# A change to a kernel

A Trainium2 kernel in Tile. Each change is traced through the code before it is run; then its result is given, and at the end why.

## The inputs

From the reference program:

~~~python
D_MODEL = 1024
BATCH = 1
SEQ = 512
DEPTH = 2
DA_HEADS = 4
DA_QK_DIM = 64
DA_V_DIM = 2 * DA_QK_DIM
DA_ROT_DIM = DA_QK_DIM // 4
ROPE_THETA = 500000.0
Q_BLOCK = 128
RET_HEADS = 4
RET_QK_DIM = 32
RET_V_DIM = 2 * RET_QK_DIM
RET_THETA = 10000.0
RET_CHUNK = 128
POOL_GROUPS = 4
POOL_DIM = 64
POOL_WINDOWS = (2, 4, 8, 16)
DA_WIDTH = DA_HEADS * DA_V_DIM
RET_WIDTH = RET_HEADS * RET_V_DIM
POOL_WIDTH = POOL_GROUPS * POOL_DIM
MIX_WIDTH = DA_WIDTH + RET_WIDTH + POOL_WIDTH
SPLIT_SIZES = (DA_HEADS * 2 * DA_QK_DIM, DA_HEADS * 2 * DA_QK_DIM, DA_WIDTH,
               RET_HEADS * RET_QK_DIM, RET_HEADS * RET_QK_DIM, RET_WIDTH, RET_WIDTH,
               POOL_WIDTH)
IN_WIDTH = 2560
D_FF = 2816
CONV_WIDTH = 3
EPS = 1e-6
HEAD_DIM = 64
N_HEADS_TOTAL = D_MODEL // HEAD_DIM
N_SB_HEADS = N_HEADS_TOTAL // 4
DIL_GROUPS = ((128, 1), (512, 4), (2048, 16))
N_DIL_GROUPS = len(DIL_GROUPS)
HEADS_PER_GROUP = (N_HEADS_TOTAL - N_SB_HEADS) // N_DIL_GROUPS
def setup_inputs(seed=0):
    out = dict(first_inputs(seed))
    for name, value in second_inputs(seed + 1).items():
        if name != "x":
            out[name + "_2"] = value
    return out
def setup_inputs(seed=0):
    import zlib
    import numpy as np
    out = dict(_drawn_inputs(seed))
    spreads = {}
    factors = {'norm_ffn1_2': 4.159, 'norm_mix_2': 3.731, 'norm_ffn2_2': 4.237}
    for name, (base, spread) in spreads.items():
        noise = np.random.default_rng([zlib.crc32(name.encode()), seed]).standard_normal(out[name].shape)
        drawn = base * np.exp(spread * noise) if base else spread * noise
        out[name] = __import__('jax').numpy.asarray(drawn.astype(out[name].dtype))
    for name, factor in factors.items():
        out[name] = (out[name] * factor).astype(out[name].dtype)
    return out
~~~

## The kernel

This version passes the check below. Parts that the changes do not touch are left out, as marked.

~~~python
import math
from contextlib import ExitStack
import ml_dtypes
import numpy as np
import concourse.bass as bass
import concourse.tile as tile
from concourse import mybir
from concourse._compat import with_exitstack
F32 = mybir.dt.float32
F32R = mybir.dt.float32r
BF = mybir.dt.bfloat16
AF = mybir.ActivationFunctionType
OP = mybir.AluOpType
AX = mybir.AxisListType.X
L = 2
D = 1024
T = 512
NT = T // 128
KD = D // 128
# ... lines 20 to 23 left out
CHUNK = 1024
# ... lines 25 to 28 left out
class Stream:
# ... lines 30 to 32 left out
        self.specs, self.raw, self.parts = [], {}, {}
# ... lines 34 to 38 left out
            t = self.raw_pool.tile([128, CHUNK], F32, name="wraw")
# ... lines 40 to 42 left out
    def split_ahead(self):
        while self.split < len(self.specs) and self.split - self.oldest < self.n_split:
            self.load_ahead()
            t = self.raw.pop(self.split)
            hi = self.split_pool.tile([128, CHUNK], F32R, name="whi")
            lo = self.split_pool.tile([128, CHUNK], F32R, name="wlo")
# ... lines 49 to 53 left out
    def take(self):
# ... lines 55 to 57 left out
        return i, self.parts[i]
    def release(self, i):
        self.done.add(i)
        del self.parts[i]
        while self.oldest in self.done:
# ... lines 63 to 65 left out
class Block:
    def __init__(self, tc, ctx, a, out):
        self.tc, self.nc, self.a, self.out = tc, tc.nc, a, out
        pool = lambda name, bufs=1, **kw: ctx.enter_context(tc.tile_pool(name=name, bufs=bufs, **kw))
        self.const = pool("const")
        self.keep = pool("keep")
        self.small = pool("small", 4)
        self.gains = pool("gains", 2)
        self.sq = pool("sq", 1)
        raw, parts = pool("wraw", 3), pool("wparts", 4)
        self.psum = pool("psum", 4, space=bass.MemoryType.PSUM)
        ctx.enter_context(tc.manual_schedule())
        self.st = Stream(self.nc, raw, parts, 3, 4)
        self.bg, self.credit = [], 0.0
        self.pending, self.clock = [], 0.0
        self.dense_tag = "a"
        self.n_half = 4
    def tick(self, ns):
        self.clock += ns
        while self.pending and self.pending[0][0] <= self.clock:
            self.pending.pop(0)[2]()
        self.credit += ns
        while self.bg and self.credit > 0:
            try:
                self.credit -= next(self.bg[0])
            except StopIteration:
# ... lines 92 to 97 stand in the diff
                pass
        self.credit = 0.0
    def bank(self, tag, name):
        return self.psum.tile([128, 512], F32, name=name, tag=tag)
    def flip(self):
        self.dense_tag = "b" if self.dense_tag == "a" else "a"
    def split_to(self, hi, lo, src, copy_from=None):
        self.nc.scalar.activation(hi, src, AF.Copy)
        self.nc.vector.tensor_sub(lo, src, hi.bitcast(F32))
    def rstd(self, out, ss, n):
        w = ss.shape[-1]
        self.nc.gpsimd.tensor_scalar(out, ss, 1.0 / n, EPS, op0=OP.mult, op1=OP.add)
        self.nc.gpsimd.tensor_tensor(out, out, self.mhalf[:, :w], op=OP.pow)
    def load_gain(self, src):
        g = self.gains.tile([128, D], F32, name="gain")
        self.nc.sync.dma_start(g, bass.AP(tensor=src.tensor, offset=src.offset, ap=[[0, 128], [1, D]]))
        return g
    def mm3a(self, ps, w, h, first, last):
        mm = self.nc.tensor.matmul
        mm(ps, w[0], h[0], start=first, stop=False)
        mm(ps, w[0], h[1], start=False, stop=False)
        mm(ps, w[1], h[0], start=False, stop=last)
    def mm3b(self, ps, h, w, first, last):
        mm = self.nc.tensor.matmul
        mm(ps, h[0], w[0], start=first, stop=False)
        mm(ps, h[0], w[1], start=False, stop=False)
        mm(ps, h[1], w[0], start=False, stop=last)
    def square_sum(self, acc, src, scale=1.0):
        s = self.sq.tile([128, 512], BF, name="sqs")
        self.nc.scalar.activation(s, src, AF.Square, scale=scale, accum_out=acc)
    def x_ready(self, t, n, ss):
        self.square_sum(ss[:, n:n + 1], self.X[:, t, n * 512:(n + 1) * 512])
    def new_h(self):
        self.H = (self.keep.tile([128, KD, T], F32R, name="h_hi"), self.keep.tile([128, KD, T], F32R, name="h_lo"))
    def x_rstd(self, ss):
        r = self.small.tile([128, 2], F32, name="rs")
# ... lines 134 to 136 left out
    def scaled_rows(self, t, r, gain):
        parts = []
        for n in range(2):
            xn = self.small.tile([128, 512], F32, name="xn", bufs=4)
# ... lines 141 to 144 left out
    def to_h(self, t, parts, tag):
        nc = self.nc
        for n in range(2):
            p = self.psum.tile([128, 4, 128], F32, name="ph", tag=tag)
            for j in range(4):
                nc.tensor.transpose(p[:, j, :], parts[n][:, j * 128:(j + 1) * 128], self.ident)
            hi = self.H[0][:, 4 * n:4 * n + 4, t * 128:(t + 1) * 128]
            lo = self.H[1][:, 4 * n:4 * n + 4, t * 128:(t + 1) * 128]
# ... lines 153 to 162 left out
    def fm(self, evacs, halves=False):
        tag = self.dense_tag
        blocks = []
        n = self.n_half if halves else 0
        if halves and n < len(evacs):
            self.fm(evacs[:n], True)
            return self.fm(evacs[n:])
        groups = [evacs] if halves else [[e] for e in evacs]
        for group in groups:
            got = []
            for e in group:
                if not halves:
                    got.append((self.st.take(), self.bank(tag, "pa"), e))
            if halves:
                for h in range(2):
                    self.flush(2 * h + 1)
                    for j, e in enumerate(group):
                        if h == 0:
                            got.append((self.st.take(), self.bank(tag, "pa"), e))
                        (i, w), ps, _ = got[j]
                        c = slice(h * 256, (h + 1) * 256)
                        self.fm_block(ps, w, c, 256)
                        if h == 1:
                            self.st.release(i)
                            got[j][2](ps)
            else:
                for (i, w), ps, e in got:
                    self.fm_block(ps, w, slice(0, 512), 512)
                    self.st.release(i)
                    e(ps)
# ... lines 193 to 197 left out
    def tm(self, nk, width, rows, evac, tag, tail=0):
        per = CHUNK // width
        n_chunks = nk // per
        head = max(0, n_chunks - tail)
        ps = [self.psum.tile([128, width], F32, name="pb", tag=tag) for _ in range(NT)]
        def one(w, k, t):
            j = k % per
            wk = [x[:, j * width:(j + 1) * width] for x in w]
            self.mm3b(ps[t], rows(k, t), wk, k == 0, k == nk - 1)
            self.tick(MM3 * width / 512)
        for c in range(head):
            i, w = self.st.take()
            for k in range(c * per, (c + 1) * per):
                for t in range(NT):
                    one(w, k, t)
            self.st.release(i)
        if head == n_chunks:
            for t in range(NT):
                evac(t, ps[t])
            return
        got = [self.st.take() for _ in range(head, n_chunks)]
        for t in range(NT):
            for c, (i, w) in enumerate(got):
                for k in range((head + c) * per, (head + c + 1) * per):
                    one(w, k, t)
                if t == NT - 1 and c < 1:
                    self.st.release(i)
            evac(t, ps[t])
        for i, w in got[1:]:
            self.st.release(i)
    def finish(self, nk, rows, gain, scale=None, post=None, final=False):
# ... lines 229 to 231 left out
        first, last = self.dense_tag, ("b" if self.dense_tag == "a" else "a")
        ss = [self.small.tile([128, 2], F32, name=f"ss{t}", tag="ss", bufs=8) for t in range(NT)]
        if post is not None:
            y0 = [None] * NT
            ys = [self.small.tile([128, 4], F32, name=f"ys{t}", tag="ss", bufs=8) for t in range(NT)]
        def part0(t, ps):
            if post is None:
                x = self.X[:, t, :512]
                nc.vector.scalar_tensor_tensor(x, ps, scale, x, op0=OP.mult, op1=OP.add)
# ... lines 241 to 244 left out
        def part1(t, ps):
            if post is None:
                x = self.X[:, t, 512:]
                nc.vector.scalar_tensor_tensor(x, ps, scale, x, op0=OP.mult, op1=OP.add)
# ... lines 249 to 253 left out
            def add():
                for n, src in ((0, y0[t]), (1, ps)):
                    x = self.X[:, t, n * 512:(n + 1) * 512]
                    nc.vector.scalar_tensor_tensor(src, src, ys[t][:, 3:4], post[:, n * 512:(n + 1) * 512],
                                                   op0=OP.mult, op1=OP.mult)
                    nc.vector.tensor_add(x, x, src)
                    if n == 0:
                        self.x_ready(t, 0, ss[t])
                normed(t)
            self.later(1600, t, add)
        def normed(t):
            self.x_ready(t, 1, ss[t])
            r = self.x_rstd(ss[t])
            def rows_of_h():
                parts = self.scaled_rows(t, r, gain)
                if final:
                    for n in range(2):
                        nc.sync.dma_start(self.out[0, t * 128:(t + 1) * 128, n * 512:(n + 1) * 512], parts[n])
# ... lines 272 to 278 stand in the diff
        self.dense_tag = last
        self.n_half = 4
        if final:
            self.flush(NT)
    def begin(self, gain):
        nc = self.nc
        self.new_h()
        for t in range(NT):
            nc.sync.dma_start(self.X[:, t], self.a["x"][0, t * 128:(t + 1) * 128])
        rows = {}
        def chain(t):
            ss = self.small.tile([128, 2], F32, name="ss", tag="ss", bufs=8)
            for n in range(2):
                self.x_ready(t, n, ss)
            rows[t] = self.scaled_rows(t, self.x_rstd(ss), gain)
        def turn(t):
            self.to_h(t, rows.pop(t), "b")
# ... lines 296 to 301 left out
    def mlp(self, conv, next_gain, final, post=None):
        nc = self.nc
        hid = (self.phase.tile([128, KF, T], F32R, name="hid_hi"), self.phase.tile([128, KF, T], F32R, name="hid_lo"))
        acts = {}
        def put(f, h):
            nc.scalar.activation(hid[0][:, f], h, AF.Copy)
            nc.vector.tensor_sub(hid[1][:, f], h, hid[0][:, f].bitcast(F32))
        def swiglu(i, ps):
            f, up = divmod(i, 2)
            if not up:
                g = self.phase.tile([128, 512], F32, name="act", bufs=3)
                nc.scalar.activation(g, ps, AF.Silu)
                acts[f] = g
            else:
                g = acts.pop(f)
                nc.vector.tensor_mul(g, g, ps)
                put(f, g)
        def conv_gelu(i, ps):
            f, val = divmod(i, 2)
            cw, cb = conv
            c = self.phase.tile([128, 512], F32, name="cv", tag="act", bufs=3)
            nc.scalar.activation(c, ps, AF.Identity, bias=cb[:, i:i + 1], scale=cw[:, 2, i:i + 1])
            for j, s in ((1, 1), (0, 2)):
                nc.vector.scalar_tensor_tensor(c[:, s:], ps[:, :T - s], cw[:, j, i:i + 1], c[:, s:],
                                               op0=OP.mult, op1=OP.add)
# ... lines 327 to 329 left out
            else:
                g = acts.pop(f)
# ... lines 332 to 334 left out
        self.fm(e[:4], halves=True)
        self.fm(e[4:])
        self.flip()
        rows = lambda k, t: [x[:, k, t * 128:(t + 1) * 128] for x in hid]
        self.finish(KF, rows, next_gain, scale=0.5, post=post, final=final)
    def mlp1(self, l, next_gain, final):
        nc, a = self.nc, self.a
        cw = self.phase.tile([128, 3, 2 * KF], F32, name="cw")
        cb = self.phase.tile([128, 2 * KF], F32, name="cb")
        nc.sync.dma_start(cw, a["conv_w"][l])
        nc.sync.dma_start(cb, a["conv_b"][l])
        post = a["norm_mlp_post"][l]
        self.mlp((cw, cb), next_gain, final, post)
    def ffn(self, l, next_gain, final):
# ... lines 349 to 354 stand in the diff
        nc.vector.stream_shuffle(sh, ps, mask)
        nc.vector.tensor_mul(out, ps, cos)
        nc.gpsimd.tensor_mul(sh, sh, sin)
        nc.gpsimd.tensor_add(out, out, sh)
    ROPE16 = [i ^ 8 if i < 16 else i for i in range(32)]
    ROPE32 = [i ^ 16 for i in range(32)]
    def fm_parts(self, tag, bufs):
        return [self.phase.tile([128, T], F32R, name=f"{tag}_{s}", tag=tag, bufs=bufs) for s in ("hi", "lo")]
    def load_masks(self):
# ... lines 364 to 443 stand in the diff
        units = [(h, t) for h in range(4) for t in range(NT)]
        e, at, rec, o = {}, {}, {}, {}
        def scores(h, t):
            n = 128 * (t + 1)
            q, k = fm[f"q{h}"], fm[f"k{h}"]
            if t == 0:
                rec[h] = self.small.tile([128, NT, 2], F32, name="rec", bufs=3)
            st = self.small.tile([128, 8], F32, name="st")
            es = []
            for m in range(2):
                p = slice(64 * m, 64 * m + 64)
                ps = self.bank(self.bg_tag, "psc")
                d = ps[:, n - 128:n]
                nc.tensor.matmul(d, self.ident_bf, self.causal_qk, start=True, stop=False, skip_group_check=True)
                nc.tensor.matmul(ps[:, :n], q[p, n - 128:n], k[p, :n], start=False, stop=True, skip_group_check=True)
                nc.vector.reduce_max(st[:, m:m + 1], ps[:, :n], axis=AX, negate=True)
                es.append((ps, self.scratch("e")))
            nc.vector.tensor_scalar(st[:, 2:4], st[:, 0:2], 0.125, None, op0=OP.mult)
            for m in range(2):
                ps, x = es[m]
                nc.scalar.activation(x[:, :n], ps[:, :n], AF.Exp, bias=st[:, 2 + m:3 + m], scale=0.125,
                                     accum_out=st[:, 4 + m:5 + m])
            r = rec[h][:, t]
            nc.vector.reciprocal(r, st[:, 4:6])
            nc.vector.scalar_tensor_tensor(st[:, 6:7], r[:, 1:2], st[:, 4:5], neglam, op0=OP.mult, op1=OP.mult)
            x0, x1 = es[0][1], es[1][1]
            nc.vector.scalar_tensor_tensor(x0[:, :n], x1[:, :n], st[:, 6:7], x0[:, :n], op0=OP.mult, op1=OP.add)
            e[h, t] = x0
        def turn(h, t):
            n = 128 * (t + 1)
            x = e.pop((h, t))
            ps = self.bank(self.bg_tag, "pat")
            for b in range(t + 1):
                nc.tensor.transpose(ps[:, b * 128:(b + 1) * 128], x[:, b * 128:(b + 1) * 128], self.ident)
            y = self.scratch("at")
            nc.scalar.activation(y[:, :n], ps[:, :n], AF.Copy)
            at[h, t] = y
        def values(h, t):
            y = at.pop((h, t))
            if t == 0:
                o[h] = self.psum.tile([128, NT, 128], F32, name="po", tag=self.bg_tag)
            for b in range(t + 1):
# ... lines 486 to 494 stand in the diff
            self.rstd(ms[:, 1], ms[:, 0], 128)
            nc.gpsimd.tensor_mul(x, x, ms[:, 1, :, None].to_broadcast([128, NT, 128]))
            return x
        def store(h, x):
# ... lines 499 to 504 stand in the diff
            if i < len(units):
                scores(*units[i])
                yield 1500
            if 1 <= i <= len(units):
                turn(*units[i - 1])
                yield 1500
            if 2 <= i <= len(units) + 1:
                h, t = units[i - 2]
                values(h, t)
                if t == NT - 1:
                    normed[h] = norm(h)
                yield 1500
            if i >= 4:
                h, t = units[i - 4]
                if t == NT - 1:
                    store(h, normed.pop(h))
                    yield 1000
    def split_scaled(self, dst, ps, col):
# ... lines 523 to 561 stand in the diff
            x = self.scratch("rc").rearrange("p (g d) -> p g d", g=8)
            nc.vector.tensor_add(x, ps, st[:, 1, :, None].to_broadcast([128, 8, 64]))
            s = self.scratch("rsq").rearrange("p (g d) -> p g d", g=8)
# ... lines 565 to 586 stand in the diff
                g = 2 * c + s
# ... lines 588 to 618 stand in the diff
        self.neg_tri, self.neg_ones = tri[:, 0], tri[:, 1]
        rope = ph.tile([128, 2, T], F32, name="rope")
        load(rope, a["c_rope16"])
        nc.scalar.preload_act_table_set("natural_log_exp_and_others")
        v = ph.tile([128, NT, 6, 3, 64], F32, name="v")
        nc.gpsimd.memset(v[:, :, :, 1], 1.0)
        v_sb = ph.tile([128, NT, 256], F32, name="v_sb")
        fm = {}
        new_fm = lambda name: ph.tile([128, T], F32, name="fm" + name, tag="fm", bufs=17)
        def dil(name):
            def evac(ps):
                fm[name] = new_fm(name)
                self.rope(fm[name], ps, self.ROPE16, rope[:, 0], rope[:, 1])
            return evac
        def plain(name, scale):
            def evac(ps):
                fm[name] = new_fm(name)
                nc.scalar.activation(fm[name], ps, AF.Copy, scale=scale)
            return evac
        def v_rows(g):
            def rows(k, t):
                return [self.tokens(x[:, k], g, t) for x in self.H]
            return rows
        def to_v(g):
            def evac(t, ps):
                nc.scalar.activation(v[:, t, 2 * g:2 * g + 2, 0::2], ps.rearrange("p (a b d) -> p a b d", a=2, b=2), AF.Copy)
            return evac
        def to_vsb(t, ps):
            nc.scalar.activation(v_sb[:, t], ps, AF.Copy)
        o_dil = (ph.tile([128, 2, T], F32R, name="od_hi"), ph.tile([128, 2, T], F32R, name="od_lo"))
        o_sb = (ph.tile([128, 2, T], F32R, name="os_hi"), ph.tile([128, 2, T], F32R, name="os_lo"))
        tag = self.dense_tag
        self.fm([dil("q0"), dil("q2"), dil("q4"), dil("k0")], halves=True)
        self.fm([dil("k2"), dil("k4")])
# ... lines 653 to 655 left out
        self.fm([dil(n) for n in ("q1", "q3", "q5", "k1", "k3", "k5")])
# ... lines 657 to 661 left out
        self.drain()
# ... lines 663 to 683 left out
        rows = lambda k, t: [x[:, t * 128:(t + 1) * 128] for x in y[k]]
        self.finish(KD, rows, next_gain, scale=1.0, final=final)
# ... lines 686 to 688 left out
    def dilated(self, half, fm, v, o_dil):
        nc = self.nc
        done = {}
        for s in range(2):
# ... lines 693 to 697 left out
            mm = lambda out, lhsT, rhs, first: nc.tensor.matmul(out, lhsT, rhs, start=first, stop=True,
                                                                skip_group_check=True)
            rows = [q[0][:, n * 128:(n + 1) * 128] for n in range(4)]
# ... lines 701 to 750 left out
                    ps = self.psum.tile([128, 4, 128], F32, name="pst", tag=self.bg_tag)
# ... lines 752 to 760 left out
            first = True
            queue = []
            for i in range(len(tiles) + 1):
# ... lines 764 to 766 left out
                if i >= 1:
                    for x, t, g, cols in queue.pop(0):
# ... lines 769 to 771 left out
                        first = False
# ... lines 773 to 777 left out
            lo, hi = slice(0, 64), slice(64, 128)
# ... lines 779 to 785 left out
    def stick(self, fm, v, o_sb):
        nc = self.nc
        mm = lambda out, lhsT, rhs, first: nc.tensor.matmul(out, lhsT, rhs, start=first, stop=True,
                                                            skip_group_check=True)
        for h in range(4):
# ... lines 791 to 807 left out
            yield 7000
            for b in range(NT):
                mm(z[b], self.neg_tri, sp[b], False)
                for b2 in range(b + 1, NT):
                    mm(z[b][:, (b2 - b) * 128:], self.neg_ones, sp[b2], False)
            w = []
            for b in range(NT):
                n = T - 128 * b
                x = self.scratch("sw")
                nc.scalar.activation(x[:, :n], z[b], AF.Exp)
                w.append(x[:, :n])
            yield 5000
            if s == 0:
                po = self.bank(self.bg_tag, "pos")
            for b in range(NT):
                mm(po[p, b * 128:], v[:, b, h * 64:(h + 1) * 64], w[b], b == 0)
            if s == 1:
                self.split_to(o_sb[0][:, c], o_sb[1][:, c], po)
            yield 1000
GAIN = {"mix1": "norm_mix_pre", "mlp1": "norm_mlp_pre", "ffn1": "norm_ffn1_2", "mix2": "norm_mix_2", "ffn2": "norm_ffn2_2"}
@with_exitstack
def body(ctx, tc, a, out, stages):
    nc = tc.nc
    B = Block(tc, ctx, a, out)
    for kind, l in stages:
        B.st.specs += [a["w_" + kind][l, i] for i in range(N_CHUNKS[kind])]
    B.ident = B.const.tile([128, 128], F32, name="ident")
    nc.sync.dma_start(B.ident, a["c_ident"])
    B.mhalf = B.const.tile([128, 8], F32, name="mhalf")
    nc.vector.memset(B.mhalf, -0.5)
    B.X = B.const.tile([128, NT, D], F32, name="X")
    gains = [a[GAIN[kind]][l] for kind, l in stages] + [a["norm_final_2"]]
    B.begin(B.load_gain(gains[0]))
    for i, (kind, l) in enumerate(stages):
        with tc.tile_pool(name=f"ph{i}", bufs=1) as B.phase:
# ... lines 843 to 849 stand in the diff
    c["c_ident"] = np.eye(128, dtype=np.float32)
    q, k = i[:, None], i[None, :]
    masked = lambda ok: np.where(ok, 0.0, NEG)
    causal = masked(k <= q)
    resid = masked((k <= q) & (k % 4 == q % 4))
# ... lines 855 to 861 stand in the diff
        half = rot // 2
        inv = np.float32(theta) ** (-np.arange(0, rot, 2, dtype=np.float32) / np.float32(rot))
        ang = (np.arange(T, dtype=np.float32)[None, :] * inv.astype(np.float32)[:, None]).astype(np.float32)
        cos, sin = np.cos(ang.astype(np.float64)), np.sin(ang.astype(np.float64))
        tab = np.zeros((128, 2, T))
        tab[:, 0] = 1.0
        for p in range(128):
            d = p % head
            if d < rot:
                tab[p, 0] = cos[d % half]
# ... lines 872 to 893 stand in the diff
    return w.reshape(L, KD, 128, n, 128).transpose(0, 3, 2, 1, 4).reshape(L, n, 128, CHUNK)
def tiles_b(w, width):
    per = CHUNK // width
    k, n = w.shape[1] // (128 * per), w.shape[2] // width
    return w.reshape(L, k, per, 128, n, width).transpose(0, 4, 1, 3, 2, 5).reshape(L, n * k, 128, CHUNK)
def arrange(inp):
    a = {}
    for name in ("x", "norm_mix_pre", "norm_mix_post", "lambda_q1", "lambda_k1", "lambda_q2", "lambda_k2",
# ... lines 902 to 915 stand in the diff
    a["w_mlp1"] = np.concatenate([pairs(up[:, :, :FF], up[:, :, FF:]), tiles_b(inp["w_down"], 512)], axis=1)
    for n in ("1", "2"):
        a["w_ffn" + n] = np.concatenate([pairs(inp[f"ffn{n}_w_gate_2"], inp[f"ffn{n}_w_up_2"]),
                                         tiles_b(inp[f"ffn{n}_w_down_2"], 512)], axis=1)
    w = inp["w_in_2"]
    fa, order = tiles_a(w), []
    take = lambda n: order.append(fa[:, n:n + 1])
    for n in (0, 2, 4, 6, 8, 10):
        take(n)
    order += [tiles_b(w[:, :, 1536 + 256 * g:1792 + 256 * g], 256) for g in range(3)]
    for n in (1, 3, 5, 7, 9, 11, 18, 19, 20, 21):
        take(n)
    order.append(tiles_b(w[:, :, 2816:3072], 256))
    for n in range(24, 40):
        take(n)
    both = np.stack([inp["w_proj_dil_2"], inp["w_proj_sb_2"]], axis=1).reshape(L, 2, 2, 128, 4, 2, 128)
    order.append(both.transpose(0, 4, 3, 5, 1, 2, 6).reshape(L, 4, 128, CHUNK))
    a["w_mix2"] = np.concatenate(order + [tiles_b(inp["w_out_2"], 512)], axis=1)
    cw = inp["conv_w"].reshape(L, 3, 2, KF, 128).transpose(0, 4, 1, 3, 2)
    a["conv_w"] = np.ascontiguousarray(cw).reshape(L, 128, 3, 2 * KF)
    cb = inp["conv_b"].reshape(L, 2, KF, 128).transpose(0, 3, 2, 1)
    a["conv_b"] = np.ascontiguousarray(cb).reshape(L, 128, 2 * KF)
    cols = np.zeros((L, 128, 8), np.float32)
    cols[:, :, 0] = inp["diff_subln"]
# ... lines 940 to 946 stand in the diff
    import concourse.bacc as bacc
    from concourse.bass_utils import run_bass_kernel_spmd
    arrays = arrange({k: np.asarray(v) for k, v in inputs.items()})
    nc = bacc.Bacc("TRN2", target_bir_lowering=False, num_devices=1)
    a = {name: nc.dram_tensor(name, x.shape, mybir.dt.from_np(x.dtype), kind="ExternalInput").ap()
         for name, x in arrays.items()}
    out = nc.dram_tensor("out", (1, T, D), F32, kind="ExternalOutput").ap()
    with tile.TileContext(nc) as tc:
# ... lines 955 to 957 left out
~~~

## The check

Each version is built for the chip and then run in the instruction-level simulator with its race detector on. The run must end, and the outputs must be finite and agree with the reference within bounds. A version can fail by a data race, a semaphore race, a deadlock, NaN or inf, wrong values, a read of memory that it has not written, or a refusal by the build. The simulator fills memory that was never written with NaN and refuses most reads of bytes that still belong to an earlier tile. Tile gives a tile its slot at its first write; tiles of one tag take their slots in the order in which the code first writes them, while other ready work may be reordered; a deadlock over slots is found when the kernel is built.

## Change 1, to the kernel above

~~~diff
--- before.py
+++ after.py
@@ -92,6 +92,12 @@
                 self.bg.pop(0)
         if not self.bg:
             self.credit = min(self.credit, 0.0)
+    def until(self, ready):
+        while not ready():
+            try:
+                next(self.bg[0])
+            except StopIteration:
+                self.bg.pop(0)
     def drain(self):
         while self.bg:
             for _ in self.bg.pop(0):
@@ -272,7 +278,7 @@
                 else:
                     self.later(1800 if t < NT - 1 else math.inf, t, lambda: self.to_h(t, parts, first))
             self.later(2300 if post is None else 4300, t, rows_of_h)
-        self.tm(nk, 512, rows, part0, first, tail=2)
+        self.tm(nk, 512, rows, part0, first)
         if not final:
             self.new_h()
         self.tm(nk, 512, rows, part1, last, tail=3 if post is None else 4)
@@ -349,6 +355,8 @@
         self.mlp(None, next_gain, final)
     def scratch(self, name):
         return self.phase.tile([128, 512], F32, name=name, tag="scr", bufs=self.n_scr)
+    def spare(self, name):
+        return self.small.tile([128, 512], F32, name=name, tag="xn", bufs=4)
     def rope(self, out, ps, mask, cos, sin):
         nc = self.nc
         sh = self.scratch("sh")
@@ -364,80 +372,81 @@
         self.bg_tag = "b" if self.dense_tag == "a" else "a"
         w = sum(n for _, n in BF_CONSTS)
         t = self.phase.tile([128, w], BF, name="masks")
-        self.nc.sync.dma_start(t, self.a["c_bf"])
+        self.nc.gpsimd.dma_start(t, self.a["c_bf"])
         at = 0
         for name, width in BF_CONSTS:
             setattr(self, name, t[:, at:at + width])
             at += width
     def mix1(self, l, next_gain, final):
         nc, a, ph = self.nc, self.a, self.phase
-        self.n_scr = 10
+        self.n_scr = 8
         lam_init = 0.8 - 0.6 * math.exp(-0.3 * l)
-        load = nc.sync.dma_start
+        load = nc.gpsimd.dma_start
+        rope_q, rope_k = [[self.scratch(f"rope_{s}{j}") for j in range(2)] for s in "qk"]
+        for src, tabs in (("c_rope_rq", rope_q), ("c_rope_rk", rope_k)):
+            for j in range(2):
+                load(tabs[j], a[src][:, j])
+        rope_da = ph.tile([128, 2, T], F32, name="rope_da")
+        load(rope_da, a["c_rope16"])
+        rope_da = rope_da[:, 0], rope_da[:, 1]
         self.load_masks()
-        rope_da = ph.tile([128, 2, T], F32, name="rope_da", tag="rope")
-        load(rope_da, a["c_rope16"])
-        lams = ph.tile([128, 4, 64], F32, name="lams")
+        lams = self.scratch("lams")[:, :256].rearrange("p (a d) -> p a d", a=4)
         for j, name in enumerate(("lambda_q1", "lambda_k1", "lambda_q2", "lambda_k2")):
             s = a[name][l]
             load(lams[:, j], bass.AP(tensor=s.tensor, offset=s.offset, ap=[[0, 128], [1, 64]]))
         cols = ph.tile([128, 8], F32, name="cols")
         load(cols, a["mix_cols"][l])
-        pw = ph.tile([128, 2, 64], F32, name="pw")
-        load(pw, a["pool_w"][l])
-        band = ph.tile([128, 2, 4, 128], F32, name="band")
+        pw = ph.tile([128, 2, 128], F32, name="pw")
+        nc.gpsimd.memset(pw, 0.0)
+        for s in range(2):
+            p = slice(64 * s, 64 * s + 64)
+            load(pw[p, :, p], a["pool_w"][l, p])
+        band = ph.tile([128, 4, 128], F32, name="band")
         load(band, a["c_band"])
-        bprev = ph.tile([128, 4, 16], F32, name="bprev")
-        load(bprev, a["c_bprev"])
-        decay = ph.tile([128, 4, T], F32, name="decay")
-        load(decay, a["c_decay"])
+        bedge = ph.tile([128, 2, 4, 16], F32, name="bedge")
+        load(bedge, a["c_bedge"])
         post = a["norm_mix_post"][l]
         lam = ph.tile([128, 8], F32, name="lam")
-        nc.vector.tensor_mul(lams[:, 0], lams[:, 0], lams[:, 1])
-        nc.vector.tensor_mul(lams[:, 2], lams[:, 2], lams[:, 3])
-        nc.vector.reduce_sum(lam[:, 0:1], lams[:, 0], axis=AX)
-        nc.vector.reduce_sum(lam[:, 1:2], lams[:, 2], axis=AX)
-        nc.scalar.activation(lam[:, 2:4], lam[:, 0:2], AF.Exp)
-        nc.vector.tensor_sub(lam[:, 4:5], lam[:, 3:4], lam[:, 2:3])
-        nc.vector.tensor_scalar(lam[:, 5:6], lam[:, 4:5], -lam_init, None, op0=OP.add)
         neglam = lam[:, 5:6]
-        nc.vector.tensor_scalar(cols[:, 0:1], cols[:, 0:1], 1.0 - lam_init, None, op0=OP.mult)
+        def lambdas():
+            nc.vector.tensor_mul(lams[:, 0], lams[:, 0], lams[:, 1])
+            nc.vector.tensor_mul(lams[:, 2], lams[:, 2], lams[:, 3])
+            nc.vector.reduce_sum(lam[:, 0:1], lams[:, 0], axis=AX)
+            nc.vector.reduce_sum(lam[:, 1:2], lams[:, 2], axis=AX)
+            nc.scalar.activation(lam[:, 2:4], lam[:, 0:2], AF.Exp)
+            nc.vector.tensor_sub(lam[:, 4:5], lam[:, 3:4], lam[:, 2:3])
+            nc.vector.tensor_scalar(lam[:, 5:6], lam[:, 4:5], -lam_init, None, op0=OP.add)
+            nc.vector.tensor_scalar(cols[:, 0:1], cols[:, 0:1], 1.0 - lam_init, None, op0=OP.mult)
         fm = {}
-        mix_da = [self.fm_parts("mda", 8) for _ in range(4)]
-        v_da = ph.tile([128, NT, 512], F32, name="v_da", tag="v_da")
+        mix = {}
+        v_da = ph.tile([128, NT, 512], F32, name="v_da")
         vg = ph.tile([128, NT, 512], F32, name="vg")
         u = ph.tile([128, NT, 256], F32, name="u")
         def to_fm(name, mask, tab):
             def evac(ps):
-                fm[name] = ph.tile([128, T], F32, name="fm" + name, tag="fm", bufs=10)
-                self.rope(fm[name], ps, mask, tab()[:, 0], tab()[:, 1])
+                fm[name] = ph.tile([128, T], F32, name="fm" + name, tag="fm", bufs=7)
+                self.rope(fm[name], ps, mask, *tab)
             return evac
         def to_tm(dst):
             def evac(t, ps):
                 nc.scalar.activation(dst[:, t], ps, AF.Copy)
             return evac
         h_rows = lambda k, t: [x[:, k, t * 128:(t + 1) * 128] for x in self.H]
-        da = lambda n: to_fm(n, self.ROPE16, lambda: rope_da)
-        self.fm([da("q0"), da("k0"), da("q1"), da("k1")], halves=True)
-        self.tm(KD, 512, h_rows, to_tm(v_da), self.dense_tag)
-        fm_order = (("q2", "k2"), ("q3", "k3"))
-        self.bg.append(self.diff_attention(fm, v_da, neglam, cols[:, 0:1], mix_da))
-        for q, k in fm_order:
-            self.fm([da(q), da(k)])
-        rope_r = ph.tile([128, 2, T], F32, name="rope_r", tag="rope")
-        load(rope_r, a["c_rope32"])
-        ret = lambda n: to_fm(n, self.ROPE32, lambda: rope_r)
-        self.fm([ret("qr"), ret("kr")])
-        self.tm(KD, 512, h_rows, to_tm(vg), self.dense_tag)
-        self.tm(KD, 256, h_rows, to_tm(u), self.dense_tag)
-        self.drain()
-        mix_rp = [self.fm_parts("fm", 10) for _ in range(4)]
-        self.bg.append(self.retention(fm, vg, decay, cols[:, 2:4], mix_rp))
-        self.bg.append(self.pooling(u, band, bprev, pw, cols[:, 4:6], mix_rp))
-        self.drain()
+        da = lambda n: to_fm(n, self.ROPE16, rope_da)
+        dense = self.dense_tag
+        self.fm([to_fm("qr", self.ROPE32, rope_q), to_fm("kr", self.ROPE32, rope_k), da("q0"), da("k0")], halves=True)
+        self.tm(KD, 512, h_rows, to_tm(vg), dense)
+        self.bg.append(self.retention(fm, vg, cols[:, 2:4], mix))
+        self.tm(KD, 256, h_rows, to_tm(u), dense)
+        lambdas()
+        self.bg.append(self.pooling(u, band, bedge, pw, cols[:, 4:6], mix))
+        self.tm(KD, 512, h_rows, to_tm(v_da), dense)
+        self.bg.append(self.diff_attention(fm, v_da, neglam, cols[:, 0:1], mix))
+        self.fm([da(n + str(h)) for h in (1, 2, 3) for n in "qk"])
         def rows(k, t):
-            c = slice(t * 128, (t + 1) * 128)
-            return [x[:, c] for x in (mix_da[k] if k < 4 else mix_rp[k - 4])]
+            k = (k + 4) % KD
+            self.until(lambda: k in mix)
+            return [x[:, t * 128:(t + 1) * 128] for x in mix[k]]
         self.finish(KD, rows, next_gain, post=post, final=final)
     def diff_attention(self, fm, v, neglam, gcol, mix):
         nc = self.nc
@@ -486,9 +495,9 @@
                 nc.tensor.matmul(o[h][:, t], y[:, b * 128:(b + 1) * 128], v[:, b, h * 128:(h + 1) * 128],
                                  start=b == 0, stop=b == t)
         def norm(h):
-            x = self.scratch("on").rearrange("p (t d) -> p t d", t=NT)
+            x = self.spare("on").rearrange("p (t d) -> p t d", t=NT)
             nc.vector.tensor_mul(x, o.pop(h), rec[h][:, :, 0:1].to_broadcast([128, NT, 128]))
-            s = self.scratch("osq").rearrange("p (t d) -> p t d", t=NT)
+            s = self.spare("osq").rearrange("p (t d) -> p t d", t=NT)
             nc.gpsimd.tensor_mul(s, x, x)
             ms = self.small.tile([128, 2, NT], F32, name="oms")
             nc.vector.reduce_sum(ms[:, 0], s, axis=AX)
@@ -499,6 +508,7 @@
             ps = self.bank(self.bg_tag, "pot")
             for t in range(NT):
                 nc.tensor.transpose(ps[:, t * 128:(t + 1) * 128], x[:, t], self.ident)
+            mix[h] = self.fm_parts("mix", 16)
             self.split_scaled(mix[h], ps, gcol)
         normed = {}
         for i in range(len(units) + 4):
@@ -523,39 +533,50 @@
         nc = self.nc
         nc.scalar.activation(dst[0], ps, AF.Identity, bias=0.0, scale=col)
         nc.vector.scalar_tensor_tensor(dst[1], ps, col, dst[0].bitcast(F32), op0=OP.mult, op1=OP.subtract)
-    def retention(self, fm, vg, decay, gcols, mix):
-        nc = self.nc
+    def retention(self, fm, vg, gcols, mix):
+        nc = self.nc
+        mm = nc.tensor.matmul
+        q, k = fm["qr"], fm["kr"]
         sg = vg[:, :, 256:]
         nc.scalar.activation(sg, sg, AF.Silu)
-        o = [self.psum.tile([128, 2, 4, 64], F32, name=f"pr{j}", tag=self.bg_tag) for j in range(2)]
-        q, k = fm["qr"], fm["kr"]
-        units = [(h, b) for h in range(4) for b in range(NT)]
-        sd, opened = {}, set()
-        def scores(h, b):
+        kt = self.scratch("kt")
+        ps = self.bank(self.bg_tag, "pkt")
+        for b in range(NT):
+            nc.tensor.transpose(ps[:, b * 128:(b + 1) * 128], k[:, b * 128:(b + 1) * 128], self.ident)
+        nc.scalar.activation(kt, ps, AF.Copy)
+        yield 1500
+        sd = []
+        for h in range(4):
             p = slice(32 * h, 32 * h + 32)
-            n = T - 128 * b
-            ps = self.bank(self.bg_tag, "prs")
-            nc.tensor.matmul(ps[:, :n], k[p, b * 128:(b + 1) * 128], q[p, b * 128:], start=True, stop=True)
-            x = self.scratch("sd")
-            nc.vector.tensor_mul(x[:, :n], ps[:, :n], decay[:, h, :n])
-            sd[h, b] = x
-        def values(h, b):
-            x = sd.pop((h, b))
-            for t in range(b, NT):
-                j = t // 2
-                nc.tensor.matmul(o[j][:, t % 2, h], x[:, (t - b) * 128:(t - b + 1) * 128],
-                                 vg[:, b, h * 64:(h + 1) * 64], start=j not in opened, stop=b == t,
-                                 skip_group_check=True)
-                opened.add(j)
-        for i in range(len(units) + 1):
-            if i < len(units):
-                scores(*units[i])
-            if i >= 1:
-                values(*units[i - 1])
-            yield 1000
+            ps = self.psum.tile([128, NT, 128], F32, name="prs", tag=self.bg_tag)
+            for b in range(NT):
+                c = slice(b * 128, (b + 1) * 128)
+                mm(ps[:, b], k[p, c], q[p, c], start=True, stop=True)
+            x = self.spare("sd").rearrange("p (b t) -> p b t", b=NT)
+            nc.vector.tensor_mul(x, ps, self.keep_kq[:, None, :].to_broadcast([128, NT, 128]))
+            sd.append(x)
+            yield 1500
+        state = self.phase.tile([128, 2, 4, 64], F32, name="state")
+        nc.gpsimd.memset(state, 0.0)
+        pst = self.psum.tile([128, 4, 64], F32, name="pst", tag=self.bg_tag)
         xs = []
         for j in range(2):
-            ps = o[j].rearrange("p t h d -> p (t h) d")
+            o = self.psum.tile([128, 2, 4, 64], F32, name="pr", tag=self.bg_tag)
+            for t in (2 * j, 2 * j + 1):
+                for h in range(4):
+                    mm(o[:, t % 2, h], sd[h][:, t], vg[:, t, h * 64:(h + 1) * 64],
+                       start=t % 2 == 0 and h == 0, stop=t == 0, skip_group_check=True)
+                if t > 0:
+                    mm(o[:, t % 2], q[:, t * 128:(t + 1) * 128], state[:, t % 2], start=False, stop=True,
+                       skip_group_check=True)
+                if t < NT - 1:
+                    mm(pst, kt[:, t * 128:(t + 1) * 128], vg[:, t, :256], start=t == 0, stop=True,
+                       skip_group_check=True)
+                    for h in range(4):
+                        p = slice(32 * h, 32 * h + 32)
+                        nc.vector.tensor_copy(state[p, (t + 1) % 2, h], pst[p, h])
+                yield 2500
+            ps = o.rearrange("p t h d -> p (t h) d")
             st = self.small.tile([128, 4, 8], F32, name="rst", bufs=2)
             nc.vector.reduce_sum(st[:, 0], ps, axis=AX, negate=True)
             nc.vector.tensor_scalar(st[:, 1], st[:, 0], 1.0 / 64, None, op0=OP.mult)
@@ -565,22 +586,25 @@
             nc.gpsimd.tensor_mul(s, x, x)
             nc.vector.reduce_sum(st[:, 2], s, axis=AX)
             self.rstd(st[:, 3], st[:, 2], 64)
-            y = self.scratch("rn")
-            nc.gpsimd.tensor_mul(y.rearrange("p (t c) -> p t c", t=2), x.rearrange("p (t h) d -> p t (h d)", t=2),
+            nc.gpsimd.tensor_mul(s.rearrange("p (t h) d -> p t (h d)", t=2), x.rearrange("p (t h) d -> p t (h d)", t=2),
                                  sg[:, 2 * j:2 * j + 2])
-            y = y.rearrange("p (g d) -> p g d", g=8)
-            nc.vector.tensor_mul(y, y, st[:, 3, :, None].to_broadcast([128, 8, 64]))
+            y = self.scratch("rn").rearrange("p (g d) -> p g d", g=8)
+            nc.gpsimd.tensor_mul(y, s, st[:, 3, :, None].to_broadcast([128, 8, 64]))
             xs.append(y)
-            yield 1000
+            yield 2500
+        yield 5000
         for c in range(2):
             ps = self.bank(self.bg_tag, "prt")
             for t in range(NT):
                 src = xs[t // 2][:, 4 * (t % 2) + 2 * c:4 * (t % 2) + 2 * c + 2]
                 nc.tensor.transpose(ps[:, t * 128:(t + 1) * 128], src.rearrange("p h d -> p (h d)"), self.ident)
-            self.split_scaled(mix[c], ps, gcols[:, c:c + 1])
+            parts = self.fm_parts("mix", 16)
+            self.split_scaled(parts, ps, gcols[:, c:c + 1])
+            mix[4 + c] = parts
             yield 1000
-    def pooling(self, u, band, bprev, pw, gcols, mix):
-        nc = self.nc
+    def pooling(self, u, band, bedge, pw, gcols, mix):
+        nc = self.nc
+        pooled = []
         for c in range(2):
             ps = self.bank(self.bg_tag, "ppl")
             for s in range(2):
@@ -588,31 +612,27 @@
                 p = slice(64 * s, 64 * s + 64)
                 for b in range(NT):
                     src = u[:, b, g * 64:(g + 1) * 64]
-                    nc.tensor.matmul(ps[p, b * 128:(b + 1) * 128], src, band[:, int(b > 0), g],
+                    nc.tensor.matmul(ps[p, b * 128:(b + 1) * 128], src, band[:, g],
                                      start=b == 0, stop=True, skip_group_check=True)
-                for b in range(NT - 1):
-                    src = u[:, b, g * 64:(g + 1) * 64]
-                    nc.tensor.matmul(ps[p, (b + 1) * 128:(b + 1) * 128 + 16], src, bprev[:, g],
+                for b in range(NT):
+                    src = u[:, max(b - 1, 0), g * 64:(g + 1) * 64]
+                    nc.tensor.matmul(ps[p, b * 128:b * 128 + 16], src, bedge[:, int(b > 0), g],
                                      start=False, stop=True, skip_group_check=True)
+                yield 2000
             x = self.scratch("pl")
             nc.scalar.activation(x, ps, AF.Copy)
-            yield 1500
-            py = self.bank(self.bg_tag, "ppy")
-            py2 = self.bank(self.bg_tag, "ppy")
-            for s, q in ((0, py), (1, py2)):
-                p = slice(64 * s, 64 * s + 64)
-                nc.tensor.matmul(q[p], pw[p, c], x[p], start=True, stop=True)
-            for s, q in ((0, py), (1, py2)):
-                p = slice(64 * s, 64 * s + 64)
-                hi, lo = [x[p] for x in mix[2 + c]]
-                nc.scalar.activation(hi, q[p], AF.Identity, bias=0.0, scale=gcols[p, c:c + 1])
-                nc.vector.scalar_tensor_tensor(lo, q[p], gcols[p, c:c + 1], hi.bitcast(F32),
-                                               op0=OP.mult, op1=OP.subtract)
-            yield 1500
+            pooled.append(x)
+        for c in range(2):
+            ps = self.bank(self.bg_tag, "ppy")
+            nc.tensor.matmul(ps, pw[:, c], pooled[c], start=True, stop=True)
+            parts = self.fm_parts("mix", 16)
+            self.split_scaled(parts, ps, gcols[:, c:c + 1])
+            mix[6 + c] = parts
+            yield 2000
     def mix2(self, l, next_gain, final):
         nc, a, ph = self.nc, self.a, self.phase
         self.n_scr = 8
-        load = nc.sync.dma_start
+        load = nc.gpsimd.dma_start
         self.load_masks()
         tri = ph.tile([128, 2, 128], F32, name="tri")
         load(tri, a["c_tri"])
@@ -843,7 +863,7 @@
             f = B.ffn if kind in ("ffn1", "ffn2") else getattr(B, kind)
             f(l, gains[i + 1], i == len(stages) - 1)
 BF_CONSTS = [("ident_bf", 128), ("causal_qk", 128), ("resid_qk", 128), ("window_qk", 256),
-             ("causal_kq", 128), ("resid_kq", 128), ("window_kq", 256), ("strict_kq", 128)]
+             ("causal_kq", 128), ("resid_kq", 128), ("window_kq", 256), ("strict_kq", 128), ("keep_kq", 128)]
 def constants():
     c = {}
     i = np.arange(128)
@@ -855,7 +875,8 @@
     window = np.concatenate([masked(k >= q), causal], axis=1)
     window_t = np.concatenate([causal.T, masked(k >= q).T], axis=1)
     strict_t = masked(k < q).T
-    c["c_bf"] = np.concatenate([np.eye(128), causal, resid, window, causal.T, resid.T, window_t, strict_t],
+    c["c_bf"] = np.concatenate([np.eye(128), causal, resid, window, causal.T, resid.T, window_t, strict_t,
+                                 (k <= q).T],
                                axis=1).astype(ml_dtypes.bfloat16)
     c["c_tri"] = np.stack([-(q >= k).astype(np.float32), -np.ones((128, 128), np.float32)], axis=1)
     def rope(head, rot, theta):
@@ -872,22 +893,21 @@
                 tab[p, 1] = -sin[d % half] if d < half else sin[d % half]
         return tab.astype(np.float32)
     c["c_rope16"] = rope(64, 16, 500000.0)
-    c["c_rope32"] = rope(32, 32, 10000.0)
-    log_g = np.log(1.0 - 2.0 ** (-5.0 - np.arange(4)))
-    diff = np.arange(T)[None, :] - i[:, None]
-    dec = np.where(diff >= 0, np.exp(np.maximum(diff, 0) * log_g[:, None, None]), 0.0) * 32 ** -0.5
-    c["c_decay"] = np.ascontiguousarray(dec.transpose(1, 0, 2)).astype(np.float32)
-    band = np.zeros((128, 2, 4, 128))
-    prev = np.zeros((128, 4, 16))
+    r = rope(32, 32, 10000.0).astype(np.float64)
+    gamma = (1.0 - 2.0 ** (-5.0 - np.arange(4)))[i // 32, None, None]
+    t = np.arange(T)[None, None, :]
+    c["c_rope_rq"] = (r * gamma ** t).astype(np.float32)
+    c["c_rope_rk"] = (r * gamma ** -t.astype(np.float64) * 32 ** -0.5).astype(np.float32)
+    band = np.zeros((128, 4, 128))
+    edge = np.zeros((128, 2, 4, 16))
     for g, w in enumerate((2, 4, 8, 16)):
-        for first in range(2):
-            for t in range(128):
-                n = min(t + 1, w) if first == 0 else w
-                band[max(0, t - w + 1):t + 1, first, g, t] = 1.0 / n
-                band[t, first, g, t] -= 1.0
+        for t in range(128):
+            band[max(0, t - w + 1):t + 1, g, t] = 1.0 / w
+            band[t, g, t] -= 1.0
         for t in range(w - 1):
-            prev[128 + t - w + 1:, g, t] = 1.0 / w
-    c["c_band"], c["c_bprev"] = band.astype(np.float32), prev.astype(np.float32)
+            edge[:t + 1, 0, g, t] = 1.0 / (t + 1) - 1.0 / w
+            edge[128 + t - w + 1:, 1, g, t] = 1.0 / w
+    c["c_band"], c["c_bedge"] = band.astype(np.float32), edge.astype(np.float32)
     return c
 def tiles_a(w):
     n = w.shape[2] // 128
@@ -902,14 +922,12 @@
                  "norm_mlp_pre", "norm_mlp_post", "norm_ffn1_2", "norm_mix_2", "norm_ffn2_2", "norm_final_2"):
         a[name] = np.ascontiguousarray(inp[name])
     w = inp["w_in"]
-    fa, order = tiles_a(w), []
-    for h in (0, 1):
+    fa = tiles_a(w)
+    order = [fa[:, 12:14], fa[:, 0:1], fa[:, 4:5], tiles_b(w[:, :, 1792:2304], 512), tiles_b(w[:, :, 2304:], 256),
+             tiles_b(w[:, :, 1024:1536], 512)]
+    for h in (1, 2, 3):
         order += [fa[:, h:h + 1], fa[:, 4 + h:5 + h]]
-    order.append(tiles_b(w[:, :, 1024:1536], 512))
-    for h in (2, 3):
-        order += [fa[:, h:h + 1], fa[:, 4 + h:5 + h]]
-    order += [fa[:, 12:14], tiles_b(w[:, :, 1792:2304], 512), tiles_b(w[:, :, 2304:], 256)]
-    a["w_mix1"] = np.concatenate(order + [tiles_b(inp["w_out"], 512)], axis=1)
+    a["w_mix1"] = np.concatenate(order + [tiles_b(np.roll(inp["w_out"], -512, axis=1), 512)], axis=1)
     def pairs(g, u):
         return np.stack([tiles_a(g), tiles_a(u)], axis=2).reshape(L, 2 * KF, 128, CHUNK)
     up = inp["w_up"]
@@ -940,7 +958,8 @@
     cols[:, :, 2:4] = inp["ret_norm"].reshape(L, 2, 128).transpose(0, 2, 1)
     cols[:, :, 4:6] = inp["pool_scale"].reshape(L, 2, 128).transpose(0, 2, 1)
     a["mix_cols"] = cols
-    a["pool_w"] = np.ascontiguousarray(inp["pool_w"].reshape(L, 2, 2, 64, 64).transpose(0, 2, 3, 1, 4)).reshape(L, 128, 2, 64)
+    pw = inp["pool_w"].reshape(L, 2, 2, 64, 64).transpose(0, 2, 3, 1, 4)
+    a["pool_w"] = np.ascontiguousarray(pw).reshape(L, 128, 2, 64)
     a.update(constants())
     return a
 def kernel(**inputs):
~~~

### Trace

1. The hunks, in order.
 - `until` pulls `bg[0]` until a condition holds.
 - `finish` part 0 loses `tail=2`.
 - `spare` draws on `small`, tag `xn`, 4 slots.
 - Constants load from gpsimd, and `n_scr` goes from 10 to 8.
 - The retention rope tables and `lams` move into `scr`. `pw` becomes block diagonal, `band` loses a dimension, `bedge` is new and `decay` goes.
 - `fm` falls to 7 slots, and `mix` (16) holds all outputs.
 - The dense order becomes qr, kr, q0, k0, vg, u, v_da, q1..k3. `rows` rotates k by 4.
 - `norm` uses `spare`.
 - Retention becomes chunked with `state` and `pst`. Pooling uses `bedge` and one matmul per pair.
 - The host side adds `keep_kq`, scaled rope tables, edges, the weight order and a rolled `w_out`.

2. Space per partition. Old: scr 20, rope 4, lams 1, pw 0.5, band 4, bprev 0.25, decay 8, mda 16, fm 20 = 73.75 KiB. New: scr 16, rope_da 4, pw 1, band 2, bedge 0.5, mix 32, fm 14, state 2, mask growth 0.25 = 71.75 KiB. The phase shrinks.

3. Do the weights match their takers? `order` is fa 12, 13, 0, 4, then 1792:2304 (4 chunks), 2304: (2), 1024:1536 (4), then 1,5,2,6,3,7. The calls take qr, kr, q0, k0, vg, u, v_da, q1, k1, q2, k2, q3, k3. `np.roll(w_out, -512, axis=1)` puts old row block 4 first, and `k = (k + 4) % KD` turns k=0 into `mix[4]`, k=4 into `mix[0]`, k=7 into `mix[3]`. They match.

4. Is each `mix[k]` written before it is read? `rows` is evaluated as an argument of `mm3b`, so `until` emits the producers ahead of that matmul. Retention sets 4 and 5, pooling 6 and 7, `store` 0 to 3. The last trip, i=19, gives `units[15]` and stores head 3, so `bg` cannot run out before `mix[3]`. An exhausted generator left in `bg` is popped by a later `tick`, once the credit is above 0. The 16 `mix` slots hold 8 pairs without reuse.

5. PSUM during `until`. Part 0 holds four banks of the dense tag, while the background uses the other tag. Attention takes two `psc`, one `pat`, one `po` and, in `store`, one `pot`; all but `po` are read out in the helper that writes them, so in code order at most three are live, within the four slots. Part 1 takes that tag only after k=7 has forced `mix[3]`. Dropping the tail changes only the loop nest, since 4 chunks of 2 k-tiles still run in k order and start and stop go by k. No cycle.

6. Could the `fm` slots deadlock? Ten tiles share seven. The 8th, k2, needs qr or kr free. The retention yields before the last read of `q` (t=3) are 1500 + 4·1500 + 3·2500 + 2500 = 17.5 us. Meanwhile u, v_da, q1, k1, q2 and k2 tick 32·MM3/2 + 32·MM3 + 4·8·MM3 = 80·MM3. `MM3` is left out; three 512-column matmuls at the warm gap in the Trainium skill's TensorE page come to about 650 ns, giving 52 us. The 10th, k3, needs q0 or k0, last read in `scores(0,3)`, 9 us into attention. Retention (about 29.5) plus pooling (12) take 41.5 us of about 62 us. Both fit.

7. Can attention outrun its inputs? `scores(1,0)` comes 13.5 us into attention. Even if attention starts with q1, k1 is made at 16·MM3, about 10.4 us. In fact the backlog lasts beyond the 31 us of u and v_da, so the margin grows. `scores(2,0)` comes at 32.5 us against k2 at about 21 us; head 3 is later still. An `MM3` above about 840 ns would matter, but nothing printed suggests it.

8. Scratch slots. Four tables plus `lams` leave three for `sh`. The fourth `sh` can take the `rope_q` slot released by qr's evacuation. Retention holds kt, one or two rn, rc and rsq beside a `sh`; `lams` ends at `lambdas()` after u. Attention holds at most two e, the earlier x0, two at and `sh`. All stay within 8 in program order.

9. `xn`: does retention's four `sd` block anything? They fill all four slots until t=3. The previous stage's rows are consumed for the first `fm`, which needs full H, before retention is appended. `norm` takes two later, and the next `scaled_rows` comes in part 1 after all of `mix`. The question closes there.

10. Retention arithmetic. `prs` block b is k_b.T q_b, rows k, columns q; `keep_kq` is `(k <= q).T`, the same orientation. The tables carry gamma^t and gamma^-t·32^-0.5, so the product gives gamma^(q-k). The largest factor is 0.96875^-511, about 1.1e7, well within fp32. Trip t=0 writes diagonal sd products, starts `pst`, and copies to state 1. t=1 reads state 1 and writes state 0. t=2 reads 0 and writes 1. t=3 reads 1 and updates nothing. The off-diagonal blocks stay at the memset's zero, so a K=128 matmul with `q` separates heads.

11. Written bits. In `o` only t%2==0, h==0 starts; every other block finds its bit clear and overwrites, then the state product adds. This is the Trainium skill's PSUM idiom of `first_mm` once per bank. `pst` starts at t=0 and adds afterwards, giving the prefix sum. In `prs` each start clears bits, not data, and each block is complete. All four K=32 matmuls of one `prs` share a row tile, so no bank gets writes from different row tiles there.

12. Pooling. For w=4, t=1, band gives 1/4 on rows 0 and 1 minus the identity, and edge 0 adds 1/2 − 1/4, making 1/2. Edge 1 rows 128+t−3 onward supply the preceding block. Columns reach t=14 for w=16, inside 16. `pw[p, :, p]` is [64,2,64], matching `pool_w[l, p]`; the memset covers the zero halves before `matmul(ps, pw[:, c], ...)` reads all 128 rows.

13. Engines. The gpsimd multiplies, `y` included, touch SBUF only, and `pst` is copied by vector. `c_bf` is bf16 on both sides, so there is no cast. `mm(pst, ..., vg[:, t, :256])` pairs a [4,64] output with a flat 256 input: equal counts, and the Trainium skill does not state a builder shape rule. The overwrite of `s` after `reduce_sum` is a tracked WAR.

14. Weighing. Nothing printed fails. The riskiest new access is the on-demand read of `mix[k]` in part 0, closed by `self.until(lambda: k in mix)`. What remains open is the hidden `MM3` pacing and the shape pairing on `pst`. The forecast is a pass.

Verdict before the run: it passes the check (chance of passing: 80 in 100).

### Result

The version passed the check.

## Why change 1 passed

A near version deadlocked:

~~~text
DeadlockException: Deadlock detected!
Tile wraw_218 (needed by I-219, InstDMACopy from kernel.py::40) is waiting for a slot of tag 'wraw' (without tag= or offset=, a tile's tag is its name) of pool 'wraw' (bufs=3); all of that tag's slots are held by wraw_208, wraw_210, wraw_212.
Tile xn_206 (needed by I-207, InstTensorScalarPtr from kernel.py::147) is waiting for a slot of tag 'xn' (without tag= or offset=, a tile's tag is its name) of pool 'small' (bufs=4); all of that tag's slots are held by lams_135, xn_177, xn_179, xn_204.
If the tiles on a line above must be live at the same time, raise bufs= for their tag or give some of them another tag.
[cut]
~~~

From that version to this one:

~~~diff
--- before.py
+++ after.py
@@ -391,5 +391,5 @@
         rope_da = rope_da[:, 0], rope_da[:, 1]
         self.load_masks()
-        lams = self.spare("lams")[:, :256].rearrange("p (a d) -> p a d", a=4)
+        lams = self.scratch("lams")[:, :256].rearrange("p (a d) -> p a d", a=4)
         for j, name in enumerate(("lambda_q1", "lambda_k1", "lambda_q2", "lambda_k2")):
             s = a[name][l]
~~~

The version holds because `lams` takes its slot in the `scr` ring: `lams = self.scratch("lams")`. It stays live from its loads at the top of `mix1` until `lambdas()`, which is emitted after the `vg` and `u` passes. With four rope tables it uses five of eight `scr` slots and leaves three for `sh`.

The near version wrote `self.spare("lams")`, a slot of tag `xn` with four slots. Its message names the holders: `lams_135`, `xn_177`, `xn_179`, `xn_204`, while `xn_206` waits. `scaled_rows` makes two `xn` tiles per row block, so two blocks in flight need all four. The dense passes need the H columns that `to_h` writes from those tiles, and the readers that free `lams` come after those passes.

That the earlier pair cannot be freed first is likely emission order, since its transposes probably follow the next `scaled_rows`; the deciding lines are left out. The `wraw` line of the message is likely the weight stream stalled behind the blocked write of `xn_206`. The rule, from the message and the check's text: a tag with too few slots for tiles live together deadlocks in the build. Retention's four `sd` tiles also need all of `xn`, but they come later.

On a chip. No chip run of this version is shown, and a pass in the simulator leaves that open.

The trace in hindsight. The forecast was right. Step 8 decided it: "Four tables plus `lams` leave three for `sh`" recounts as 8 − 5 = 3, and `lams` does end at `lambdas()`. Step 9 counted the `xn` users but did not say that a setup tile there would collide with the pending rows, which is what the near version shows. Recounted: 73.75 and 71.75 KiB, 17.5, 29.5 and 12 us, 80·MM3, 13.5 and 32.5 us. Steps 6 and 7 guessed the left-out `MM3`; the build found no slot deadlock and the run ended with right values, so those doubts close in the simulator. The `pst` shape pairing of step 13 was accepted too.

To carry over. When a setup tile is placed in a shared tag, compare its last read in emission order with the slots that the tag's other users need before then, including work still pending from the preceding stage.
